# A change to a kernel

A Trainium2 kernel in raw Bass. Each change is traced through the code before it is run; then its result is given, and at the end why.

## The inputs

From the reference program:

~~~python
D_MODEL = 1024
BATCH = 1
SEQ = 256
DEPTH = 2
HEAD_DIM = 64
MLA_HEADS = 6
MLA_NOPE = 64
MLA_ROPE = 32
MLA_V = 64
MLA_Q_RANK = 256
MLA_KV_RANK = 128
ROPE_THETA = 10000.0
MLA_Q_BLOCK = 128
MOBA_HEADS = 6
MOBA_BLOCK = 256
MOBA_TOPK = 3
MOBA_Q_CHUNK = 32
DIL_PATTERNS = ((128, 1), (512, 4), (2048, 16))
DIL_GROUP_HEADS = 4
DIL_HEADS = DIL_GROUP_HEADS * len(DIL_PATTERNS)
N_ALIBI = DIL_HEADS + MOBA_HEADS
N_BRANCHES = 3
D_FF = 2816
NORM_EPS = 1e-6
NEG_INF = -1e30
MLA_IN = MLA_Q_RANK + MLA_KV_RANK + MLA_ROPE
MOBA_IN = 3 * MOBA_HEADS * HEAD_DIM
DIL_IN = 3 * DIL_HEADS * HEAD_DIM
GATE_IN = N_BRANCHES * D_MODEL
IN_COLS = MLA_IN + MOBA_IN + DIL_IN + GATE_IN
MLA_OUT = MLA_HEADS * MLA_V
MOBA_OUT = MOBA_HEADS * HEAD_DIM
DIL_OUT = DIL_GROUP_HEADS * HEAD_DIM
D_MIX = D_MODEL
FOX_HEADS = D_MIX // (4 * HEAD_DIM)
FOX_WIDTH = FOX_HEADS * HEAD_DIM
CONV_CH = D_MIX // 4
CONV_TAPS = 31
NSA_HEADS = D_MIX // (2 * HEAD_DIM)
NSA_WIDTH = NSA_HEADS * HEAD_DIM
def setup_inputs(seed=0):
    out = dict(first_inputs(seed))
    for name, value in second_inputs(seed + 1).items():
        if name != "x":
            out[name + "_2"] = value
    return out
def setup_inputs(seed=0):
    import zlib
    import numpy as np
    out = dict(_drawn_inputs(seed))
    spreads = {}
    factors = {'ffn1_norm': 7.964,
     'mix_norm': 8.0,
     'q_norm': 8.0,
     'kv_norm': 8.0,
     'ffn2_norm': 8.0,
     'final_norm': 5.236,
     'norm_g_2': 5.225,
     'conv_b_2': 5.202,
     'conv_ln_g_2': 8.0,
     'conv_ln_b_2': 8.0,
     'cmp_pe_k_2': 8.0,
     'cmp_pe_v_2': 3.525,
     'final_g_2': 2.736}
    for name, (base, spread) in spreads.items():
        noise = np.random.default_rng([zlib.crc32(name.encode()), seed]).standard_normal(out[name].shape)
        drawn = base * np.exp(spread * noise) if base else spread * noise
        out[name] = jnp.asarray(drawn.astype(out[name].dtype))
    for name, factor in factors.items():
        out[name] = (out[name] * factor).astype(out[name].dtype)
    return out
~~~

## The kernel

This version passes the check below. Parts that the changes do not touch are left out, as marked.

~~~python
from contextlib import ExitStack
import itertools
import math
import numpy as np
import concourse.bass as bass
from concourse import mybir
F = mybir.dt.float32
FR = mybir.dt.float32r
ALU = mybir.AluOpType
ACT = mybir.ActivationFunctionType
AX = mybir.AxisListType.X
DEPTH = 2
# ... lines 13 to 90 left out
T1_COLS, T2_COLS, T2_GAIN = 18 * 256, 1872, 2560
# ... lines 92 to 94 left out
class Engine:
    def __init__(self, sem):
        self.sem, self.count, self.todo, self.seen = sem, 0, [], {}
    def wait(self, *tokens):
        for tok in tokens:
            if tok is None:
# ... lines 101 to 104 left out
            sem, value = tok
            if self.seen.get(id(sem), 0) < value:
                self.seen[id(sem)] = value
                self.todo.append(lambda e, s=sem, v=value: e.wait_ge(s, v))
    def op(self, emit, *tokens, mark=True):
        self.wait(*tokens)
        if not mark:
            self.todo.append(emit)
            return None
        self.count += 1
        self.todo.append(lambda e: emit(e).then_inc(self.sem, 1))
        return self.sem, self.count
# ... lines 117 to 119 left out
class Ring:
    given = itertools.count(1)
    def __init__(self, items, at=None, free=None, age=None):
        self.items = list(items)
        self.at = list(range(len(self.items))) if at is None else at
        self.free = [None] * len(self.items) if free is None else free
        self.age = [0] * len(self.items) if age is None else age
# ... lines 127 to 132 left out
def weave(side, steps, main, main_steps):
    owed, n = 0.0, main_steps / steps
    for weight in side:
        owed += n * (1 if weight is None else weight)
        while owed >= 1:
            owed -= 1
            next(main, None)
    for _ in main:
# ... lines 141 to 147 left out
def pause(n):
    for _ in range(n):
        yield
def until(ready):
    while not ready():
        yield
def drain(gen):
    for _ in gen:
        pass
def build(nc, W, gains, qkg, cst, tab1, tab2, x_in, out, widths, tags):
    ctx = ExitStack()
    with ctx:
        made = {}
        def sb(name, shape, dt=F, c=ctx):
            made[name] = made.get(name, -1) + 1
            return c.enter_context(nc.sbuf_tensor(f"{name}_{made[name]}", shape, dt))
        sem = lambda name: ctx.enter_context(nc.semaphore(name))
        x = sb("x", [128, 2, 1024])
        hh = sb("hh", [128, 8, 256], FR)
        hl = sb("hl", [128, 8, 256], FR)
        raw = [sb(f"raw{i}", [128, CH]) for i in range(NRAW)]
        whi = [sb(f"whi{i}", [128, CH], FR) for i in range(NSPLIT)]
        wlo = [sb(f"wlo{i}", [128, CH], FR) for i in range(NSPLIT)]
        kc = sb("kc", [128, K_END])
        tab = sb("tab", [128, T1_COLS])
        wk = sb("wk", [128, 3072])
        half = sb("half", [128, 4])
        stat = sb("stat", [128, 256])
        mean1 = sb("mean1", [128, 128])
        rsb = sb("rsb", [128, 256])
        idr = sb("idr", [128, 128], FR)
        hide = sb("hide", [128, 128], FR)
        banks = [ctx.enter_context(nc.psum_tensor(f"bank{i}", [128, 512], F)) for i in range(8)]
# ... lines 181 to 183 left out
        pe, act, dve, pool, sp = (Engine(sem(n)) for n in ("s_pe", "s_act", "s_dve", "s_pool", "s_sp"))
        s_raw = [sem(f"s_raw{i}") for i in range(NRAW)]
        s_misc = [sem(f"s_misc{i}") for i in range(6)]
        dma_count = {}
        def load(dst, src, s, *tokens):
            sp.wait(*tokens)
            sp.todo.append(lambda e: e.dma_start(dst, src).then_inc(s, 16))
            dma_count[id(s)] = dma_count.get(id(s), 0) + 16
            return s, dma_count[id(s)]
        bank_free, bank_age = [None] * 8, [0] * 8
        MM, SB, TB, OB, WB, M2, O2, EB, S1, TT, XB = (
            Ring(banks, at, bank_free, bank_age)
            for at in ([0, 1, 2], [3, 4], [5, 6], [7], [0, 1, 2, 3, 4, 7], [0, 1], [7, 2], [0, 1, 4, 2, 7],
                       [3], [5], [6]))
        class Stream:
# ... lines 199 to 205 stand in the diff
                    c = self.asked
                    self.asked += 1
                    for f in self.also.pop(c, []):
                        f()
                    i = c % NRAW
                    self.landed[c] = load(raw[i][:, 0:widths[c]], W[c, :, 0:widths[c]], s_raw[i],
                                          self.raw_free.get(c - NRAW))
            def prepare(self, low=None):
                c = self.split
                self.split += 1
# ... lines 216 to 219 left out
                free = self.done_tok.get(c - NSPLIT)
                high = act.op(lambda e: e.activation(whi[i][:, 0:w], r[:, 0:w], ACT.Copy),
                              self.landed[c], free)
                if tags[c] in POOL_LOW and c % 3 == 0:
                    low = pool
                def later():
                    tok = (low or dve).op(lambda e: e.tensor_tensor(wlo[i][:, 0:w], r[:, 0:w],
                                                                    whi[i][:, 0:w].bitcast(F), ALU.subtract),
                                          self.landed[c], high, free)
                    self.parts[c] = [high, tok]
# ... lines 230 to 237 stand in the diff
                    self.prepare(low)
                    self.lows()
                    n -= 1
            def next(self, tag):
                c = self.at
                assert tags[c] == tag, (tags[c], tag, c)
                self.at += 1
                self.lows()
                while self.split < c + NSPLIT and self.split in self.landed and (
# ... lines 247 to 253 stand in the diff
                return c, whi[i], wlo[i], self.parts[c]
            def done(self, c, tok):
                self.done_tok[c] = tok
                if tags[c] in WHOLE:
                    self.raw_free[c] = tok
                    self.fetch()
        st = Stream()
        def mm3(dst, a, b, start, stop, *tokens, mark=False):
            (ah, al), (bh, bl) = a, b
# ... lines 263 to 281 left out
        def tt(eng, dst, a, b, o, *tokens):
            return eng.op(lambda e: e.tensor_tensor(dst, a, b, o), *tokens)
        def ts(eng, dst, a, s1, s2, o1, o2, *tokens):
            if s2 is None:
# ... lines 286 to 290 left out
        def parts_of(hi, lo, src, *tokens):
            h = a_copy(hi, src, *tokens)
            return h, tt(dve, lo, src, hi.bitcast(F), ALU.subtract, h, *tokens)
        def at_tile(a_ready, t, k):
            if isinstance(a_ready, dict):
                return [a_ready[t, k // 4]] if t is not None else [a_ready[0, k // 4], a_ready[1, k // 4]]
            return a_ready
        def row_group(tag, nk, per, w, a, a_ready, take, hold=1, norm=None, ring=None, fine=False):
            ring = ring or MM
            got = [ring.take() for _ in range(2)]
            k = 0
            while k < nk:
                held = []
                for _ in range(hold):
                    held.append((k, min(per, nk - k), st.next(tag)))
                    k += per
                for t in range(2):
                    for n_, (k0, n, (c, ch, cl, ready)) in enumerate(held):
# ... lines 309 to 317 left out
                        if t == 1:
                            st.done(c, tok)
                            if len(held) > 1:
                                st.ahead(1)
                    if k >= nk:
                        ring.give(got[t][0], take(t, got[t][1], tok))
                    if t == 0:
                        st.lows()
# ... lines 326 to 329 left out
        def col_tile(tag, dst, nk, a, a_ready, *tokens):
            c, ch, cl, ready = st.next(tag)
            for k in range(nk):
# ... lines 333 to 335 left out
                if k == nk // 2 - 1:
                    st.lows()
                    yield None
            st.done(c, tok)
            yield tok
        def col_pair(tag, a, a_ready, take, ring=None):
            ring = ring or MM
            i, bank, free = ring.take()
            for n in range(2):
                for tok in col_tile(tag, bank[:, n * 256:(n + 1) * 256], 8, a, a_ready, free):
                    if tok is None or n == 0:
# ... lines 347 to 349 left out
        x_tok = [[None, None], [None, None]]
        def out_rows(tag, nk, a, a_ready, scale, after, order=None, ring=None):
            ring = ring or WB
            got = [ring.take() for _ in range(4)]
            lhs = a if callable(a) else lambda k, t: [p[:, k, t * 128:(t + 1) * 128] for p in a]
            held = HELD
            def block(t, at, ck):
                c, ch, cl, ready = ck
                k = order[at] if order else at
                for n in range(2):
                    _, bank, free = got[2 * t + n]
# ... lines 361 to 365 left out
            def add(t, tok):
                by, by_tok = scale(t)
                for n in range(2):
                    i, bank, _ = got[2 * t + n]
                    xs = x[:, t, n * 512:(n + 1) * 512]
                    x_tok[t][n] = stt(xs, bank[:, :], by, xs, ALU.mult, ALU.add, tok, by_tok, x_tok[t][n])
                    ring.give(i, x_tok[t][n])
                    after.first(t, n)
            for k in range(nk - held):
                ck = st.next(tag)
                block(0, k, ck)
                st.lows()
                st.done(ck[0], block(1, k, ck))
                yield
            cks = [st.next(tag) for _ in range(held)]
# ... lines 381 to 385 left out
            for n, ck in enumerate(cks):
                tok = block(1, nk - held + n, ck)
                st.done(ck[0], tok)
                if n == 1:
                    after.second(0)
                if n < held - 1:
                    st.ahead(1)
            add(1, tok)
        def mean_square(col, t, src, scratch, *tokens):
            ss = [stat[:, col + i:col + i + 1] for i in range(2)]
            for h in range(2):
                hs = slice(h * 512, (h + 1) * 512)
                a = a_fn(scratch[:, t, hs], src[:, t, hs], ACT.Square, *tokens, accum_out=ss[h])
# ... lines 399 to 403 left out
        class Norm:
            count = 0
            xn_free = [None, None]
            def __init__(self, gains=1):
                self.n, self.gains = Norm.count, gains
                Norm.count += gains
# ... lines 410 to 416 left out
            def first(self, t, h):
                self.row[t][h] = x_tok[t][h]
            def turn(self, t, n):
                i, bank, free = TB.take()
                for k in range(4):
                    src = x[:, t, (n * 4 + k) * 128:(n * 4 + k + 1) * 128]
                    tok = tr(bank[:, k * 128:(k + 1) * 128], src, self.row[t][n], free, mark=(k == 3))
                if self.gains == 2:
                    g, g_tok = both_gains, both_tok
                else:
                    g, g_tok = kc[:, K_GAIN + self.n * 8:K_GAIN + (self.n + 1) * 8], kc_tok
                each = [(bank[:, k * 128:(k + 1) * 128], g[:, n * 4 + k:n * 4 + k + 1],
                         *(z[:, n * 4 + k, t * 128:(t + 1) * 128] for z in (hh, hl))) for k in range(4)]
                for src, gk, hi, lo in each:
                    high = a_scaled(hi, src, gk, tok, g_tok)
                for src, gk, hi, lo in each:
                    low = stt(lo, src, gk, hi.bitcast(F), ALU.mult, ALU.subtract, high, g_tok)
                TB.give(i, low)
                self.ready[t, n] = low
                self.turned = tok
            def squares(self, t):
                if self.gains == 1:
                    self.spreads(t)
                    return
                if t == 1:
                    self.spreads(0)
                s1 = [stat[:, self.col(t) + 4 + h:self.col(t) + 5 + h] for h in range(2)]
                for h in range(2):
                    hs = slice(h * 512, (h + 1) * 512)
# ... lines 446 to 452 stand in the diff
                if self.gains == 2:
                    self.spreads(1)
            def spreads(self, t):
                Norm.xn_free[t], ss, v = mean_square(self.col(t), t, x, xn, x_tok[t], Norm.xn_free[t])
                if self.gains == 1:
                    r = inverse_root(self.rs(t), ss, v)
                else:
                    s1 = [stat[:, self.col(t) + 4 + h:self.col(t) + 5 + h] for h in range(2)]
                    b = tt(pool, s1[0], s1[0], s1[1], ALU.add, self.first_ms[t])
                    r1 = inverse_root(s1[1], s1[0], b)
                    for _ in range(2):
# ... lines 464 to 466 left out
                    self.kept = self.kept + [(t, s1[1], r1)] if t else [(t, s1[1], r1)]
                b = ts(pool, self.rs_half(t), self.rs(t), 0.5, 1.0, ALU.mult, ALU.mult, r)
                self.rs_tok[t] = b
            def second(self, t):
                for n in range(2):
                    self.turn(t, n)
                self.squares(t)
            def keep(self):
                for t, r1, r1_tok in self.kept:
                    d = v_scaled(x[:, t, :], x[:, t, :], r1, r1_tok, x_tok[t], Norm.xn_free[t])
                    x_tok[t] = [d, d]
# ... lines 478 to 486 left out
        class Last:
            def __init__(self):
                self.n = Norm.count
                Norm.count += 1
            def first(self, t, h):
                n, g = self.n, tab[:, T2_GAIN + 1024:T2_GAIN + 2048]
                col = (2 * n + t) * 6
                hs = slice(h * 512, (h + 1) * 512)
                a_fn(xn[:, t, hs], x[:, t, hs], ACT.Square, x_tok[t][h], Norm.xn_free[t],
# ... lines 496 to 498 left out
                a = act.sem, act.count
# ... lines 500 to 503 left out
                for q in range(2):
                    qs = slice(q * 512, (q + 1) * 512)
                    x_tok[t][q] = stt(x[:, t, qs], x[:, t, qs], rs, g[:, qs], ALU.mult, ALU.mult, b, tab2_tok, a)
                Last.done = load(out[t * 128:(t + 1) * 128, :], x[:, t, :], s_misc[3], x_tok[t])
            def second(self, t):
                return
        def h_last():
            return pe.sem, pe.count
        def ffn(norm, after):
            with ExitStack() as c:
                gh = sb("gh", [128, FF_T, 256], FR, c)
                gl = sb("gl", [128, FF_T, 256], FR, c)
                low_tok = [[] for _ in range(FF_T)]
                rows = wk[:, 2048:3072].rearrange("p (t n) -> p t n", t=2)
                silu, both, turned_tok = [None, None], [None, None], [region[0], region[0]]
                def turn_rows(k0, m):
                    for t in range(2):
# ... lines 521 to 526 left out
                        _, low = parts_of(gh[:, k0:k0 + m, tsl], gl[:, k0:k0 + m, tsl],
                                          bank[:, 0:m * 128].rearrange("p (k n) -> p k n", k=m), tok, region[0])
# ... lines 529 to 552 left out
                region[0] = h_last()
                yield
        region = [None]
        class Att:
# ... lines 557 to 590 left out
            def turn(self, u):
                u["pslot"], pt, pfree = self.p.take()
                u["pt"] = pt
                u["got"] = []
                for g in range(0, u["n"], 4):
                    m = min(4, u["n"] - g)
                    i, bank, free = TB.take()
                    for k in range(m):
                        tok = tr(bank[:, k * 128:(k + 1) * 128], u["buf"][:, (g + k) * 128:(g + k + 1) * 128],
                                 u["exp"], free, mark=(k == m - 1))
                    self.n += 1
                    f = v_copy if self.n % 2 else a_copy
                    d = f(pt[:, g * 128:(g + m) * 128], bank[:, 0:m * 128], tok, pfree)
                    TB.give(i, d)
                    u["got"].append(d)
                self.s.give(u["slot"], tok)
            def values(self, u):
                g = u["group"]
                if g["at"] == 0:
                    g["o"] = OB.take()
                i, bank, free = g["o"]
                o = bank[:, u["col"]:u["col"] + 64]
                for k in range(u["n"]):
                    tok = mm(o, u["pt"][:, k * 128:(k + 1) * 128], u["v"][k], k == 0, k == u["n"] - 1,
                             u["got"], free, u["ready"], mark=(k == u["n"] - 1))
                self.p.give(u["pslot"], tok)
                g["at"] += 1
                if g["at"] == g["size"]:
                    OB.give(i, g["finish"](bank, tok, self.later))
            def run(self, units):
                n = len(units)
                for i in range(n + self.lag + 1):
                    due, self.later2, self.later = self.later2, self.later, []
                    steps = 0
                    if 0 <= i - self.lag < n:
                        self.turn(units[i - self.lag])
                        steps += 1
                    if 0 <= i - self.lag - 1 < n:
                        self.values(units[i - self.lag - 1])
# ... lines 630 to 638 left out
        def attend(kind, make_units, width):
            yield from Att([h_last(), (dve.sem, dve.count)], width).run(make_units(kind))
        def mixer1(norm, l, after):
            with ExitStack() as c:
                base = region[0]
                qT = sb("qT", [96, 6, 256], F, c)
                kT = sb("kT", [96, 6, 256], F, c)
                vml = sb("vml", [128, 2, 384], F, c)
                vmo = sb("vmo", [128, 2, 384], F, c)
                vdi = sb("vdi", [128, 2, 768], F, c)
                qk = sb("qk", [128, 18, 256], F, c)
                aT = sb("aT", [128, 2, 384], F, c)
                sts = sb("sts", [128, 160], F, c)
                c2 = ExitStack()
                qtm = sb("qtm", [128, 2, 576], F, c2)
                ktm = sb("ktm", [128, 2, 576], F, c2)
                a1 = sb("a1", [128, 2, 416], F, c2)
                ch_ = sb("ch_", [128, 3, 256], FR, c2)
                cl_ = sb("cl_", [128, 3, 256], FR, c2)
                gq = sb("gq", [128, 384], F, c2)
# ... lines 659 to 693 left out
                for _ in range(3):
                    next(first_vdi)
                c_ready = []
                for t in range(2):
# ... lines 698 to 701 left out
                    _, low = parts_of(ch_[:, :, t * 128:(t + 1) * 128], cl_[:, :, t * 128:(t + 1) * 128],
# ... lines 703 to 781 left out
                bh = sb("bh", [128, 8, 256], FR, c)
                bl = sb("bl", [128, 8, 256], FR, c)
                gates = sb("gates", [128, 2, 3, 1024], F, c)
# ... lines 785 to 788 left out
                def group(size, kt0, den_tok, den):
# ... lines 790 to 793 left out
                    def finish(bank, tok, later, t=None):
# ... lines 795 to 800 left out
                        def turn():
                            i, tb, free = TB.take()
                            for k in range(nt):
                                tk = tr(tb[:, k * 128:(k + 1) * 128], aT[:, slot, k * 128:(k + 1) * 128], d, free,
                                        mark=(k == nt - 1))
                            aT_free[slot] = tk
                            tsl = slice(g["t"] * 128, (g["t"] + 1) * 128)
                            _, low = parts_of(bh[:, kt0:kt0 + nt, tsl], bl[:, kt0:kt0 + nt, tsl],
                                              tb[:, 0:w].rearrange("p (k n) -> p k n", k=nt), tk, freed)
                            TB.give(i, low)
                            br_ready[kt0 // 3].append(low)
                        later.append(turn)
# ... lines 813 to 816 left out
                def make_units(kind):
                    units = []
                    for t in range(2):
# ... lines 820 to 827 left out
                        for h in range(H_):
# ... lines 829 to 834 left out
                            elif kind == "moba":
                                b0 = 64 * (h % 2)
                                bk = [([(0, nkey, [(qk[b0:b0 + 64, h // 2, tsl],
                                                    qk[b0:b0 + 64, 3 + h // 2, 0:nkey])])],
                                       tab[:, (12 + h) * 256 + lo_:(13 + h) * 256])]
# ... lines 840 to 842 left out
                            else:
# ... lines 844 to 846 left out
                                for gs in sets:
# ... lines 848 to 852 left out
                                    tb_ = tab[:, h * 768:(h + 1) * 768].rearrange("p (g n) -> p g n", g=3)
# ... lines 854 to 880 left out
                def gated(hf, b, t, bank, tok):
                    hs = slice(hf * 512, hf * 512 + 512)
                    g = gates[:, t, b, hs]
                    if b == 0:
                        m_tok[hf, t] = stt(m[:, t, hs], g, 1.0, bank[:, :], ALU.add, ALU.mult, tok, gate_tok[t, 2 * b + hf],
# ... lines 886 to 889 left out
                    m_tok[hf, t] = tt(pool, m[:, t, hs], m[:, t, hs], z, ALU.add, p, m_tok[hf, t])
                    tmp.give(i, m_tok[hf, t])
                    return p
                def turn_merged(hf):
                    lows = []
                    for t in range(2):
# ... lines 896 to 901 left out
                        _, low = parts_of(hh[:, hf * 4:hf * 4 + 4, tsl], hl[:, hf * 4:hf * 4 + 4, tsl],
                                          bank[:, :].rearrange("p (k n) -> p k n", k=4), tok, h_free)
                        TB.give(i, low)
                        lows.append(low)
                    merged[hf * 4:hf * 4 + 4] = [dict(enumerate(lows))] * 4
                    return tok
                def branches():
                    got = {}
                    for hf, c4 in BRANCH_BLOCKS:
                        c_, wh, wl, ready = st.next("branch")
                        for j in range(2):
# ... lines 913 to 925 left out
                            if j == 0:
                                st.lows()
                        st.done(c_, tok)
# ... lines 929 to 932 left out
                for _ in range(2):
# ... lines 934 to 939 left out
                for _ in range(3):
# ... lines 941 to 944 left out
                region[0] = h_last()
# ... lines 946 to 948 left out
        def limited(gen, n):
            for _ in range(n):
                got = next(gen, "end")
                if got == "end":
                    return
                yield got
        nm_at = [0]
        nmt = sb("nmt", [128, 128])
        def nm_pair():
# ... lines 958 to 991 stand in the diff
            par = tab[:, T2_PAR + l * PW_COLS:T2_PAR + (l + 1) * PW_COLS]
            tri = tab[:, T2_TRI:T2_TRI + 512].rearrange("p (t n) -> p t n", t=2)
            bd = tab[0:120, T2_BD:T2_BD + 512].rearrange("p (h d) -> p h d", d=64)
            rep = tab[0:15, T2_R:T2_R + 120]
            (ntm, n3, qTh, qTl, kTh, kTl, fqh, fql, fkh, fkl, xT2, hidr, bl32, hid, kcv, kch, kcl, vbd, yp, cv, glu,
             rgn, rgf, rgc, fa, fb, ls, cumh, cuml, oc, oa, ysh, ysl, sm, cw, ntmp, zero) = T.values()
            H = (hh, hl)
            toks = {}
            def pair_parts(high, low, src, *tokens):
# ... lines 1001 to 1004 left out
                for g in range(2):
                    p = slice(64 * g, 64 * g + 64)
                    lo = tt(dve, low[p, :, g, :], src[p], high[p, :, g, :].bitcast(F), ALU.subtract, hi[g], *tokens)
# ... lines 1008 to 1017 left out
            def conv_in(n):
                yt = stt(yp[:, n, 30:286], glu[:, n, 1, :], 1.0, glu[:, n, 0, :], ALU.add, ALU.mult, toks["tanh"], base)
                toks["glu_read"] = yt
                w = par[:, PW_TAPS + n * 31:PW_TAPS + (n + 1) * 31]
                return cv[:, n, 0, :], w, par[:, PW_B + n:PW_B + n + 1], yt
            def conv():
                got = [conv_in(n) for n in range(2)]
                s = [None, None]
                for j in range(31):
                    for n, (acc, w, bias, yt) in enumerate(got):
                        y = yp[:, n, j:j + 256]
                        if j == 0:
                            s[n] = ts(dve, acc, y, w[:, 0:1], bias, ALU.mult, ALU.add, yt, zero, base, tab2_tok)
# ... lines 1031 to 1076 left out
            def with_taps(gen, n):
                for w in gen:
                    for _ in range(n):
# ... lines 1080 to 1106 left out
            def decay():
# ... lines 1108 to 1119 left out
                d6 = tt(dve, ls[:, :, 0:16].rearrange("p t (n h) -> p t n h", n=4), z4, az4, ALU.subtract, d5, e3,
                        zero, base)
                yield from pause(3)
                i, bank, free = XB.take()
                for t in range(2):
                    tok = mm(bank[:, 0:256], ls[:, t, :], tri[:, t, :], t == 0, t == 1, d6, free, mark=(t == 1))
                cp = parts_of(cumh[:, :], cuml[:, :], bank[:, 0:256], tok, base)
                XB.give(i, cp[1])
                yield
                ch32 = cumh[:, :].bitcast(F)
# ... lines 1130 to 1143 left out
            def turn_n():
                toks["nT"] = {}
                for t in range(2):
                    for n in range(2):
# ... lines 1148 to 1154 left out
                        if n == 0:
                            h = a_fn(qTh[:, :, tsl], src, ACT.Copy, tok, base, scale=-0.125)
                            d = stt(qTl[:, :, tsl], src, -0.125, qTh[:, :, tsl].bitcast(F), ALU.mult, ALU.subtract,
                                    h, tok, base)
                        else:
                            h, d = pair_parts(kTh[:, :, :, tsl], kTl[:, :, :, tsl], src, tok, zero, base)
# ... lines 1161 to 1163 left out
            def tiles():
                def take_fqk(n):
                    def f(bank, tok):
# ... lines 1167 to 1171 left out
                        else:
                            toks["fk"] = list(pair_parts(fkh[:, :, :, :], fkl[:, :, :, :], v, d, zero, base))
# ... lines 1174 to 1176 left out
                for kv in range(2):
                    for q in range(4):
                        c_, wr, _, ready = st.next("cmp")
# ... lines 1180 to 1184 left out
                        st.done(c_, tok)
# ... lines 1186 to 1210 left out
            def conv_out():
                yield from until(lambda: "cgs" in toks)
                for n in range(2):
                    z = ts(dve, cv[:, n, 0, :], cv[:, n, 0, :], par[:, PW_G + n:PW_G + n + 1],
                           par[:, PW_LB + n:PW_LB + n + 1], ALU.mult, ALU.add, toks["ln"])
                e = a_fn(cv[:, :, 1, :], cv[:, :, 0, :], ACT.Tanh, z, scale=0.5)
                yield from pause(2)
                d = stt(cv[:, :, 1, :], cv[:, :, 1, :], 1.0, cv[:, :, 0, :], ALU.add, ALU.mult, e)
                _, ylow = parts_of(ysh[:, :, :], ysl[:, :, :], cv[:, :, 1, :], d, base)
                yield from pause(3)
                yield from until(lambda: len(blocks) <= 2)
                c_, wh, wl, ready = st.next("pw")
# ... lines 1223 to 1229 left out
                st.done(c_, tok)
                tmp = cv[:, :, 0, :]
# ... lines 1232 to 1234 left out
                _, low = parts_of(ysh[:, :, :], ysl[:, :, :], tmp, d)
                yield from pause(2)
# ... lines 1237 to 1267 left out
            def nsa_pairs(t, br):
                den, last = 80 + 32 * t + 16 * (br - 1), {}
                g = {"left": 4, "finish": fin_nsa(t, br, den, last), "last": last}
                for h in range(4):
                    nkey, tsl = 128 * (t + 1), slice(t * 128, (t + 1) * 128)
                    qh, ql = (z[:, h, tsl] for z in (qTh, qTl))
                    kh, kl = (z[:, br - 1, :, 0:nkey] for z in (kTh, kTl))
# ... lines 1275 to 1280 left out
            def fox_pairs(t):
                den, last = 144 + 16 * t, {}
                g = {"left": 2, "finish": fin_fox(t, den, last), "last": last}
                for j in range(2):
                    nkey, tsl = 128 * (t + 1), slice(t * 128, (t + 1) * 128)
                    qh, ql = (z[:, j, tsl] for z in (fqh, fql))
                    kh, kl = (z[:, j, :, 0:nkey] for z in (fkh, fkl))
# ... lines 1288 to 1315 left out
            def turn(u):
                m = 2 * (u["t"] + 1)
                u["pi"], pt, pfree = pring.take()
                u["pt"] = pt
                i, bank, free = TT.take()
                for k in range(m):
                    tok = tr(bank[:, k * 128:(k + 1) * 128], u["buf"][:, k * 128:(k + 1) * 128], u["exp"], free,
                             mark=(k == m - 1))
                turned_n[0] += 1
                f = v_copy if turned_n[0] % 3 == 0 else a_copy
                u["got"] = f(pt[:, 0:m * 128], bank[:, 0:m * 128], tok, pfree)
                TT.give(i, u["got"])
                sring.give(u["i"], tok)
            def values(u):
                g, n = u["group"], u["t"] + 1
                if "o" not in g:
                    g["o"] = O2.take()
                i, bank, free = g["o"]
                for q in range(2):
                    for k in range(n):
                        tok = mm(bank[:, u["col"][q]:u["col"][q] + 64],
                                 u["pt"][:, (q * n + k) * 128:(q * n + k + 1) * 128], u["v"][q][k], k == 0, k == n - 1,
                                 u["got"], free, u["v_ready"], mark=(q == 1 and k == n - 1))
                pring.give(u["pi"], tok)
                toks["v_read"] = tok
                g["left"] -= 1
                if not g["left"]:
                    O2.give(i, g["finish"](bank, tok))
            kct = []
            def compressed():
                yield from until(lambda: "hid" in toks)
                i, src, tok = toks["hid"]
                c = math.sqrt(2 / math.pi)
                yield
                e = a_fn(hidr[:, :, :], src, ACT.Square, tok, base)
                yield from pause(2)
                d = ts(dve, hidr[:, :, :], hidr[:, :, :], 0.044715 * c, c, ALU.mult, ALU.add, e)
                d = tt(dve, hidr[:, :, :], hidr[:, :, :], src, ALU.mult, d)
                yield from pause(4)
                e = a_fn(hidr[:, :, :], hidr[:, :, :], ACT.Tanh, d)
# ... lines 1356 to 1362 stand in the diff
                        tok = tr(bank[:, (2 * kv + k) * 30:(2 * kv + k + 1) * 30],
# ... lines 1364 to 1370 stand in the diff
                    for g in range(2):
                        for k in range(2):
                            tok = mm(bank[0:15, kv * 128 + g * 64:kv * 128 + (g + 1) * 64],
                                     hid[:, kv, k * 30 + g * 15:k * 30 + (g + 1) * 15], w2[:, k, :],
                                     k == 0, k == 1, hid_tok, free, tab2_tok, mark=(kv == 1 and g == 1 and k == 1))
                d = v_copy(kcv[:, :, :], bank[0:15, 0:256].rearrange("p (a b) -> p a b", a=2), tok, base)
                XB.give(i, d)
                yield from pause(2)
                kc3 = kcv[:, 0, :].rearrange("p (g d) -> p g d", g=2)
                cc = kc[0:15, K_COSC:K_COSC + 8].unsqueeze(1).broadcast_to([15, 2, 8])
                sc = kc[0:15, K_SINC:K_SINC + 8].unsqueeze(1).broadcast_to([15, 2, 8])
                mt = [sm[0:15, 320 + q * 16:320 + (q + 1) * 16].rearrange("p (g d) -> p g d", g=2) for q in range(4)]
                v1, v2 = kc3[:, :, 0:8], kc3[:, :, 8:16]
                r = [tt(pool, mt[0], v1, cc, ALU.mult, d, base), tt(pool, mt[1], v2, sc, ALU.mult, d, base),
                     tt(pool, mt[2], v1, sc, ALU.mult, d, base), tt(pool, mt[3], v2, cc, ALU.mult, d, base)]
                r1 = tt(pool, v1, mt[0], mt[1], ALU.subtract, r)
                r2 = tt(pool, v2, mt[2], mt[3], ALU.add, r, r1)
                yield from pause(5)
                i, bank, free = XB.take()
                tok = tr(bank[:, 0:15], kcv[:, 0, :], r2, free, mark=True)
# ... lines 1391 to 1397 stand in the diff
                    vb = tt(dve, vbd[:, 4 * g:4 * g + 4, :],
                            bank[0:120, g * 64:(g + 1) * 64].unsqueeze(1).broadcast_to([120, 4, 64]),
                            bd[:, 4 * g:4 * g + 4, :], ALU.mult, tok, base)
                XB.give(i, vb)
                yield from pause(3)
                s0 = [cw[:, t, 0:120] for t in range(2)]
                s3 = [z.rearrange("p (h n) -> p h n", n=15) for z in s0]
                d1, d3, e1, d7, d8 = [], [], [], [], []
                for t in range(2):
                    cm = kc[:, K_CM + t * 15:K_CM + (t + 1) * 15].unsqueeze(1).broadcast_to([128, 4, 15])
                    i, bank, free = XB.take()
                    for h in range(4):
                        q2, k2 = ([z[:, h, t * 128:(t + 1) * 128] for z in (qTh, qTl)],
                                  [z[:, :, :].rearrange("p g n -> p (g n)") for z in (kch, kcl)])
# ... lines 1412 to 1416 left out
                    yield from pause(3)
# ... lines 1418 to 1424 left out
                yield from pause(2)
# ... lines 1426 to 1438 left out
                yield from pause(3)
                for t in range(2):
                    yield from until(lambda: t in acc_tok)
                    i, bank, free = XB.take()
                    tok = mm(bank[:, :], cw[0:120, 2 + t, :], vbd[:, :, :].rearrange("p h d -> p (h d)"), True, True,
# ... lines 1444 to 1447 left out
                    yield from pause(3)
            def layer_norm():
                yield from pause(2)
                i, bank, free = O2.take()
                for n in range(2):
                    tok = mm(bank[:, 0:256], mean1[:, :], cv[:, n, 0, :], n == 0, n == 1, toks["conv"], free,
                             mark=(n == 1))
                d = tt(dve, cv[:, :, 0, :], cv[:, :, 0, :], bank[:, 0:256].unsqueeze(1).broadcast_to([128, 2, 256]),
# ... lines 1456 to 1458 left out
                q = a_fn(cv[:, :, 1, :], cv[:, :, 0, :], ACT.Square, d, base)
                yield from pause(3)
                i, bank, free = O2.take()
                for t in range(2):
                    for n in range(2):
                        tok = mm(bank[:, t:t + 1], cv[:, n, 1, t * 128:(t + 1) * 128], mean1[:, 0:1], n == 0, n == 1,
# ... lines 1465 to 1469 left out
                yield from pause(3)
# ... lines 1471 to 1474 left out
                e = tt(dve, cv[:, :, 0, :], cv[:, :, 0, :], bank[:, 0:256].unsqueeze(1).broadcast_to([128, 2, 256]),
# ... lines 1476 to 1481 left out
            def nsa_out(t):
                yield from until(lambda: parts_in[t] == 3 and parts_in[1] >= 2 and ("ng", t) in toks)
                yield from pause(2 - 2 * t)
# ... lines 1485 to 1487 left out
                yield from pause(2)
# ... lines 1489 to 1492 left out
                _, low = parts_of(qTh[:, :, tsl], qTl[:, :, tsl], bank[:, :].rearrange("p (k n) -> p k n", k=4), tok,
# ... lines 1494 to 1497 left out
            def fox_out():
                lows = []
# ... lines 1500 to 1504 left out
                yield from pause(2)
# ... lines 1506 to 1510 left out
                _, low = parts_of(fqh[:, :, :], fql[:, :, :], bank[:, :].rearrange("p (k n) -> p k n", k=2), tok, read)
                O2.give(i, low)
                yield from pause(2)
# ... lines 1514 to 1525 left out
            for _ in range(4):
# ... lines 1527 to 1531 left out
            free_w = [h_last(), (dve.sem, dve.count)]
# ... lines 1533 to 1538 left out
            owed, main_left = [0.0], [True]
            def tick():
                owed[0] += 22 / 54
                while owed[0] >= 1 and main_left[0]:
                    owed[0] -= 1
                    main_left[0] = next(main, "end") != "end"
                for z in sides:
                    next(z, None)
                if not main_left[0] and owed[0] >= 1.2 and blocks and mixed[OUT2[4 - len(blocks)]]:
                    owed[0] = 0.0
# ... lines 1549 to 1570 stand in the diff
            while blocks:
                for z in sides:
                    next(z, None)
                if mixed[OUT2[4 - len(blocks)]]:
                    blocks.pop()
                    next(ending)
            for z in sides:
                drain(z)
            mixed[4:8] = [nsa_low] * 4
            next(ending)
            drain(finale)
            yield from ending
            region[0] = h_last()
# ... lines 1584 to 1586 left out
        x_tok = [[load(x[:, 0, :], x_in[0:128, :], s_misc[4])] * 2, None]
        st.fetch(2)
        x_tok[1] = [load(x[:, 1, :], x_in[128:256, :], s_misc[2])] * 2
        st.fetch()
# ... lines 1591 to 1598 left out
        for n in range(2):
            cur.turn(0, n)
            st.prepare()
            st.lows()
# ... lines 1603 to 1606 left out
        for l in range(DEPTH):
            nxt = Norm()
            if l == 0:
                for n in range(6):
                    ts_ = slice(n * T1_COLS // 6, (n + 1) * T1_COLS // 6)
                    def piece(ts_=ts_):
                        tab_at[0] = load(tab[:, ts_], tab1[:, ts_], s_misc[5])
                    st.also[20 + 7 * n] = [piece]
            run_phase(ffn(cur, nxt))
            tab_tok = tab_at[0]
            if l == 0:
                dve.wait(kc_tok)
                act.wait(kc_tok)
            cur, nxt = nxt, Norm()
            run_phase(mixer1(cur, l, nxt))
# ... lines 1622 to 1627 stand in the diff
                        tab_at[0] = load(tab[:, ts_], tab2[:, ts_], s_misc[5], done)
                    st.also[st.asked + 16 + 7 * n] = [piece]
                for n in range(2):
                    def piece(n=n):
                        tab_at[0] = load(tab[:, T2_GAIN + n * 1024:T2_GAIN + (n + 1) * 1024], gains[n], s_misc[5], done)
                    st.also[st.asked + 37 + 7 * n] = [piece]
# ... lines 1634 to 1640 stand in the diff
            cur = nxt
        sp.wait(Last.done)
        assert st.at == len(widths)
        block = ctx.enter_context(nc.Block())
        @block.sync
        def _(e):
            sp.run(e)
        @block.gpsimd
        def _(e):
            pool.run(e)
        @block.scalar
        def _(e):
            act.run(e)
        @block.vector
        def _(e):
            dve.run(e)
        @block.tensor
        def _(e):
# ... lines 1659 to 1661 left out
def constants():
# ... lines 1663 to 1676 left out
    for (c, s), tab in (((K_COS, K_SIN), rot(10000.0, 32, pos)), ((K_COS2, K_SIN2), rot(500000.0, 16, pos))):
        for at, a in zip((c, s), tab):
# ... lines 1679 to 1698 left out
    for h in range(4):
        for g, (ok, _) in enumerate(((dist <= 128, 1), (dist % 4 == 0, 4), (dist % 16 == 0, 16))):
# ... lines 1701 to 1711 left out
def params(inp, l):
    p = np.zeros((128, PW_COLS), np.float32)
    p[:, PW_TAPS:PW_TAPS + 62] = inp["conv_w_2"][l].reshape(31, 2, 128).transpose(2, 1, 0).reshape(128, 62)
    for at, name in ((PW_B, "conv_b_2"), (PW_G, "conv_ln_g_2"), (PW_LB, "conv_ln_b_2")):
        p[:, at:at + 2] = inp[name][l].reshape(2, 128).T
    for at, name in ((PW_PEK, "cmp_pe_k_2"), (PW_PEV, "cmp_pe_v_2")):
        p[:, at:at + 16] = inp[name][l].reshape(16, 128).T
# ... lines 1719 to 1722 left out
def kernel(**inputs):
# ... lines 1724 to 1727 left out
    widths = [sum(p[4] for p in pieces) for _, pieces in plan]
    W = np.zeros((len(plan), 128, CH), np.float32)
    for c, (_, pieces) in enumerate(plan):
# ... lines 1731 to 1738 left out
    for n, (name, l) in enumerate(GAINS):
        kc[:, K_GAIN + n * 8:K_GAIN + (n + 1) * 8] = (inp[name] if l is None else inp[name][l]).reshape(8, 128).T
# ... lines 1741 to 1747 left out
    aps = {k: nc.dram_tensor(k, v.shape, F, kind="ExternalInput").ap() for k, v in arrays.items()}
    out = nc.dram_tensor("out", (256, 1024), F, kind="ExternalOutput").ap()
    build(nc, **aps, out=out, widths=widths, tags=[t for t, _ in plan])
    r = run_bass_kernel_spmd(nc, [arrays], core_ids=[0])
    return r.results[0]["out"].reshape(1, 256, 1024)
~~~

## The check

Each version is built for the chip and then run in the instruction-level simulator with its race detector on. The run must end, and the outputs must be finite and agree with the reference within bounds. A version can fail by a data race, a semaphore race, a deadlock, NaN or inf, wrong values, a read of memory that it has not written, or a refusal by the build. The simulator fills memory that was never written with NaN and refuses most reads of bytes that still belong to an earlier tile. The race detector takes semaphore waits and drains, with what follows from them, as order. Queue order serves between TensorE's matmuls and transposes, except in the row-tile case below; on another engine it does not order a compute instruction's write after an earlier compute instruction's read, whatever the distance. It also counts as data races, when nothing orders them, two engines on one PSUM bank and 32-partition quadrant, reads included; two matmuls from different row tiles of one tiling mode into one bank and quadrant; and two Pool instructions in which different Q7 cores both read or both write the same 16 partitions, the cores being counted from each operand's start partition. A wait on an engine's compute instruction covers its earlier compute instructions. Most reads of SBUF or PSUM bytes last written under another tensor's name are refused, padding included.

## Change 1, to the kernel above

~~~diff
--- before.py
+++ after.py
@@ -199,7 +199,7 @@
             def __init__(self):
                 self.at = self.split = self.asked = 0
                 self.landed, self.parts, self.done_tok, self.raw_free = {}, {}, {}, {}
-                self.owed, self.also = [], {}
+                self.owed, self.also, self.kept = [], {}, 0
             def fetch(self, first=NRAW):
                 while self.asked < min(len(widths), first) or (
                         self.asked < len(widths) and self.asked - NRAW in self.raw_free):
@@ -230,8 +230,8 @@
                     self.raw_free[c] = [high, tok]
                     self.fetch()
                 self.owed.append(later)
-            def lows(self):
-                while self.owed:
+            def lows(self, kept=None):
+                while len(self.owed) > (self.kept if kept is None else kept):
                     self.owed.pop(0)()
             def ahead(self, n, low=None):
                 while n and self.split in self.landed and self.split - NSPLIT in self.done_tok:
@@ -247,7 +247,7 @@
                         self.split < NSPLIT or self.split - NSPLIT in self.done_tok):
                     self.prepare()
                 if c not in self.parts:
-                    self.lows()
+                    self.lows(0)
                 if tag in WHOLE:
                     return c, raw[c % NRAW], None, self.parts[c]
                 i = c % NSPLIT
@@ -446,7 +446,7 @@
                     a1 = a_fn(xn[:, t, hs], x[:, t, hs], ACT.Square, x_tok[t][h], Norm.xn_free[t], accum_out=s1[h])
                 for h in range(2):
                     hs = slice(h * 512, (h + 1) * 512)
-                    x_tok[t][h] = tt(pool, x[:, t, hs], x[:, t, hs], tab[:, T2_GAIN + h * 512:T2_GAIN + (h + 1) * 512],
+                    x_tok[t][h] = tt(dve if t else pool, x[:, t, hs], x[:, t, hs], tab[:, T2_GAIN + h * 512:T2_GAIN + (h + 1) * 512],
                                      ALU.mult, a1, self.turned, tab_at[0])
                 self.first_ms[t] = a1
             def late(self):
@@ -958,34 +958,48 @@
             i = nm_at[0] % 64
             nm_at[0] += 1
             return nmt[:, 2 * i:2 * i + 2]
-        def mixer2_tiles():
-            base = region[0]
+        def zeroed_tiles(base):
+            Z = {
+                "kTh": sb("kTh", [128, 2, 2, 256], FR),
+                "kTl": sb("kTl", [128, 2, 2, 256], FR),
+                "fkh": sb("fkh", [128, 2, 2, 256], FR),
+                "fkl": sb("fkl", [128, 2, 2, 256], FR),
+                "kch": sb("kch", [128, 2, 16], FR),
+                "kcl": sb("kcl", [128, 2, 16], FR),
+                "yp": sb("yp", [128, 2, 286]),
+                "ls": sb("ls", [128, 2, 128]),
+            }
+            Z["zero"] = []
+            def clear():
+                Z["zero"] += [pool.op(lambda e, z=z: e.memset(z, 0.0), base)
+                              for z in (Z["kTh"][:, :, :, :].bitcast(F), Z["kTl"][:, :, :, :].bitcast(F),
+                                        Z["kch"][:, :, :].bitcast(F), Z["kcl"][:, :, :].bitcast(F), Z["ls"][:, :, :],
+                                        Z["fkh"][:, :, :, :].bitcast(F), Z["fkl"][:, :, :, :].bitcast(F),
+                                        Z["yp"][:, :, 0:30])]
+            return Z, clear
+        def mixer2_tiles(Z):
             new = lambda name, shape, dt=F: sb(name, shape, dt)
             T = {
                 "ntm": new("ntm", [128, 2, 1024]), "n3": new("n3", [128, 2, 284]),
                 "qTh": new("qTh", [128, 4, 256], FR), "qTl": new("qTl", [128, 4, 256], FR),
-                "kTh": new("kTh", [128, 2, 2, 256], FR), "kTl": new("kTl", [128, 2, 2, 256], FR),
+                "kTh": Z["kTh"], "kTl": Z["kTl"],
                 "fqh": new("fqh", [128, 2, 256], FR), "fql": new("fql", [128, 2, 256], FR),
-                "fkh": new("fkh", [128, 2, 2, 256], FR), "fkl": new("fkl", [128, 2, 2, 256], FR),
+                "fkh": Z["fkh"], "fkl": Z["fkl"],
                 "xT2": new("xT2", [128, 2, 2, 128]), "hidr": new("hidr", [30, 2, 256]),
                 "bl32": new("bl32", [128, 2, 480]), "hid": new("hid", [128, 2, 60]),
-                "kcv": new("kcv", [15, 2, 128]), "kch": new("kch", [128, 2, 16], FR),
-                "kcl": new("kcl", [128, 2, 16], FR), "vbd": new("vbd", [120, 8, 64]),
-                "yp": new("yp", [128, 2, 286]), "cv": new("cv", [128, 2, 2, 256]),
+                "kcv": new("kcv", [15, 2, 128]), "kch": Z["kch"],
+                "kcl": Z["kcl"], "vbd": new("vbd", [120, 8, 64]),
+                "yp": Z["yp"], "cv": new("cv", [128, 2, 2, 256]),
                 "glu": new("glu", [128, 2, 2, 256]), "rgn": new("rgn", [128, 2, 512]),
                 "rgf": new("rgf", [128, 2, 256]), "rgc": new("rgc", [128, 2, 256]),
                 "fa": new("fa", [128, 2, 256], FR), "fb": new("fb", [128, 2, 2, 256], FR),
-                "ls": new("ls", [128, 2, 128]), "cumh": new("cumh", [128, 256], FR),
+                "ls": Z["ls"], "cumh": new("cumh", [128, 256], FR),
                 "cuml": new("cuml", [128, 256]), "oc": new("oc", [128, 2, 512]),
                 "oa": new("oa", [128, 2, 256]), "ysh": new("ysh", [128, 2, 256], FR),
                 "ysl": new("ysl", [128, 2, 256], FR), "sm": new("sm", [128, 400]),
                 "cw": new("cw", [128, 4, 128]), "ntmp": tab[:, 2048:2560],
             }
-            T["zero"] = [pool.op(lambda e, z=z: e.memset(z, 0.0), base)
-                         for z in (T["kTh"][:, :, :, :].bitcast(F), T["kTl"][:, :, :, :].bitcast(F),
-                                   T["kch"][:, :, :].bitcast(F), T["kcl"][:, :, :].bitcast(F), T["ls"][:, :, :],
-                                   T["fkh"][:, :, :, :].bitcast(F), T["fkl"][:, :, :, :].bitcast(F),
-                                   T["yp"][:, :, 0:30])]
+            T["zero"] = Z["zero"]
             return T
         def mixer2(norm, l, after, T):
             base = region[0]
@@ -1356,7 +1370,7 @@
                 yield from pause(3)
                 toks["gelu"] = stt(hidr[:, :, :], hidr[:, :, :], 1.0, src, ALU.add, ALU.mult, e)
                 M2.give(i, toks["gelu"])
-                yield from pause(4)
+                yield from pause(5)
                 i, bank, free = XB.take()
                 for kv in range(2):
                     for k in range(2):
@@ -1364,7 +1378,7 @@
                                  hidr[:, kv, k * 128:(k + 1) * 128], toks["gelu"], free, mark=(kv == 1 and k == 1))
                 hid_tok = v_scaled(hid[:, :, :], bank[:, 0:120].rearrange("p (a b) -> p a b", a=2), 0.5, tok, base)
                 XB.give(i, hid_tok)
-                yield from pause(3)
+                yield from pause(4)
                 i, bank, free = XB.take()
                 for kv in range(2):
                     w2 = par[:, (PW_W2K, PW_W2V)[kv]:(PW_W2K, PW_W2V)[kv] + 128].rearrange("p (k d) -> p k d", k=2)
@@ -1391,7 +1405,7 @@
                 kct.extend(pair_parts(kch[:, :, 0:15].unsqueeze(1), kcl[:, :, 0:15].unsqueeze(1),
                                       bank[:, 0:15].unsqueeze(1), tok, zero, base))
                 XB.give(i, kct[1])
-                yield from pause(3)
+                yield from pause(5)
                 i, bank, free = XB.take()
                 tok = mm(bank[0:120, 0:128], rep, kcv[:, 1, :], True, True, d, free, mark=True)
                 for g in range(2):
@@ -1549,22 +1563,23 @@
                     blocks.pop()
                     next(ending)
             blocks = [0] * 4
+            st.kept = 1
             todo = iter_chain(nsa_pairs(0, 1), nsa_pairs(0, 2), nsa_pairs(1, 1), fox_pairs(0), fox_pairs(1),
                               nsa_pairs(1, 2))
             n, at_pair = 20, []
             for i in range(n + 3):
                 late[0] = not main_left[0]
+                if 0 <= i - 2 < n:
+                    turn(at_pair[i - 2])
+                if 0 <= i - 3 < n:
+                    values(at_pair[i - 3])
                 if i < n:
                     at_pair.append(next(todo))
                     scores(at_pair[i])
+                for _ in range(3 if i < n else 2):
                     tick()
-                if 0 <= i - 2 < n:
-                    turn(at_pair[i - 2])
-                tick()
-                if 0 <= i - 3 < n:
-                    values(at_pair[i - 3])
-                tick()
                 yield
+            st.kept = 0
             Norm.xn_free = [toks["v_read"]] * 2
             next(finale)
             drain(main)
@@ -1622,6 +1637,8 @@
             cur, nxt = nxt, Norm(gains=1 + (l == DEPTH - 1))
             if l == DEPTH - 1:
                 done = dve.sem, dve.count
+                Z, clear = zeroed_tiles([region[0], done, (act.sem, act.count)])
+                st.also[st.asked + 27] = [clear]
                 for n in range(3):
                     ts_ = slice(n * T2_COLS // 3, (n + 1) * T2_COLS // 3)
                     def piece(ts_=ts_):
@@ -1634,7 +1651,7 @@
             run_phase(ffn(cur, nxt))
             tab2_tok = tab_at[0]
             cur = nxt
-        tiles2 = mixer2_tiles()
+        tiles2 = mixer2_tiles(Z)
         for l in range(DEPTH):
             nxt = Last() if l == DEPTH - 1 else Norm()
             run_phase(mixer2(cur, l, nxt, tiles2))
~~~

### Trace

1. Hunks in order.
 - `Stream` gains `kept`; `lows(kept)` may leave owed `wlo` subtractions unissued; `next` flushes with `lows(0)`.
 - `squares`: the `x[:, 1, hs]` gain multiply moves from Pool to VectorE.
 - `zeroed_tiles` allocates kTh, kTl, fkh, fkl, kch, kcl, yp, ls before the last ffn; `clear` issues their eight memsets. `mixer2_tiles(Z)` reuses them.
 - `compressed`: pauses 4→5, 3→4, 3→5.
 - Pair loop: `turn` and `values` come before `scores`, ticks grouped after; `st.kept = 1` around the loop.
 - Driver: `Z, clear`, with `st.also[st.asked + 27] = [clear]`.

2. `kept`. Could `next(c)` hand out a chunk whose low part was never issued? For every chunk that is split, `parts[c]` is written only inside `later`. With one entry left in `owed`, `if c not in self.parts: self.lows(0)` pops everything before `return c, whi[i], wlo[i], self.parts[c]`. Example: chunks 10 and 11 prepared, `lows()` pops 10 and leaves 11; `next` for 11 finds no parts and pops it. The missing token cannot occur.

3. Does the held entry starve the loader? The load of c needs `raw_free[c - NRAW]`, set in `later` of c-NRAW or in `done` for WHOLE tags. Chunk c-NRAW went through `next` before c, so its `later` ran and called `fetch`. The load of c is therefore issued in time. Slot reuse: `later` carries its own `free`, `high` and `landed`, and the raw slot is released only by `[high, tok]`. A delayed subtraction still precedes the reload of `raw[i]`. A matmul cannot read the old `wlo`, since it waits on `ready`, which includes `tok`. This change moves issue times only.

4. The VectorE multiply. Operands are x and tab, both fp32 in SBUF starting at partition 0, so legal and in one quadrant. Waits are `a1, self.turned, tab_at[0]`. `a1` is the second Square on ScalarE, so it covers the first, and both waited on `x_tok[t][h]`; the earlier VectorE write of x is ordered by that chain, not by queue order. For t = 1, `second(1)` runs `turn(1, 0)` and `turn(1, 1)` first, so `self.turned` covers the transposes that read x. The result goes into `x_tok[1][h]`, which `mean_square` takes. Token form is the same for either engine. The Trainium skill (DVE page) warns that the drain does not secure a same-engine read after write; here semaphores stand in between.

5. Z space. kTh, kTl, fkh, fkl are 2·2·256·4 = 4096 B each, 16384; kch and kcl 128 each; yp 2288; ls 1024: 19952 B. During ffn, gh + gl, with the FF_T = 22 that D_FF gives, are 2·22528 = 45056, so 65008 B. mixer1's late layout is qT and kT 12288, vml and vmo 6144, vdi 6144, qk 18432, aT 3072, sts 640, bh and bl 16384, gates 24576: 87680 B. That fit in the same area. The mixer2 set has the same members as before. Space suffices.

6. Memsets against mixer1's bytes. Z takes offsets 0 to about 19952: qT, kT, vml, vmo, part of vdi, if freed space is reused from the bottom. `base` is `[region[0], done, (act.sem, act.count)]`, taken after `run_phase(mixer1)`. It covers PE up to the end of mixer1 and every VectorE and ScalarE instruction then issued. Pool's own earlier accesses? Queue order would not do, but the results of the Pool adds printed in `gated` are consumed by PE in `turn_merged`, and PE's final instruction is waited on; that gives a semaphore chain for those adds. The lines that fill qT and kT are left out, so no more is claimed there.

7. gh and gl move up by about 19952, so gl now ends at about 65008 rather than 45056 and reaches sts, bh, bl and about the first 1904 B of gates. Is `region[0]` alone enough for these? bh and bl are PE operands. sts feeds the attention finish whose aT result PE transposes. gates are read in `gated`; `m_tok` passes through the Pool add and the transposes in `turn_merged`, then through PE's output matmuls before `region[0] = h_last()`. Each reader precedes that PE token by semaphores; `parts_of(gh..., region[0])` therefore orders both writers.

8. When does `clear` run? Keys: +16, +23, +30 for tab2, +37, +44 for gains, +27 for clear; no key is overwritten. `squares` in that ffn uses the gains loaded at +37, so +27 has already been asked. `Z["zero"]` is the same list object that grows by `+=`, and `T["zero"] = Z["zero"]` keeps last place in the dict, so `T.values()` unpacks in the old order. Readers still take it: `pair_parts(..., zero, base)`, and the j == 0 tap has `yt, zero, base`. Names are right: the memset writes under the very tensors later read. Pool deadlock: `base` holds only counts already issued, so no cycle.

9. Pair loop. i = 0: scores 0, three ticks. i = 2: turn 0, scores 2, ticks. i = 3: turn 1, values 0, scores 3. i = 20: turn 18, values 17, two ticks; i = 22: values 19, two ticks. Tick counts equal the old ones. sring: before, scores(i) took a slot while i-1 and i-2 were held; now turn(i-2) gives first, so demand falls from 3 to 2. pring: turn still takes before values gives, unchanged.

10. Do `turn` or `values` now run before their tokens exist? `u["exp"]` comes from scores two trips earlier, `u["got"]` from the previous trip's turn. The finishers run up to two ticks earlier than before; their bodies are left out, so any token they need from main cannot be tested.

11. O2 is banks 7 and 2. A group opens at its first values and gives at its last, and ticks still fall three per trip between (two from i = 20), so pressure from the side generators hardly changes. Every bank handover carries its free token; the order of turn and values adds no unguarded access.

12. Pauses: `compressed` comes four steps later. Could `drain(z)` spin on an `until` in another generator? The order of `sides` is left out. The loop has about 60 ticks, plus the `while blocks` loop, so four steps look affordable. "pw" against the output chunks is still fixed by `len(blocks) <= 2`.

13. Weighing. Riskiest new access: the early Pool memsets over mixer1's bytes, closed by `zeroed_tiles([region[0], done, (act.sem, act.count)])`. No printed line shows a failure; what remains is hidden finishers and the order of the side generators. The forecast is a pass.

Verdict before the run: it passes the check (chance of passing: 80 in 100).

### Result

The version passed the check. It also gave the right result on a Trainium2 chip.

## Why change 1 passed

A near version read memory that it had not written, or went out of bounds:

~~~text
RuntimeError: Attempt to read data for sbuf tensor yp_0 (id: 79) accessed memory that's potentially conflicting with
  - vmo_1 (line 163, 
~~~

From that version to this one:

~~~diff
--- before.py
+++ after.py
@@ -1639,5 +1639,5 @@
                 done = dve.sem, dve.count
                 Z, clear = zeroed_tiles([region[0], done, (act.sem, act.count)])
-                st.also[st.asked + 30] = [clear]
+                st.also[st.asked + 27] = [clear]
                 for n in range(3):
                     ts_ = slice(n * T2_COLS // 3, (n + 1) * T2_COLS // 3)
~~~

The easiest place to break is the dictionary key that schedules the memsets. `st.also` holds one list per chunk number, and a plain assignment replaces what was there. `st.also[st.asked + 27] = [clear]` is followed, with `asked` unchanged, by `st.also[st.asked + 16 + 7 * n] = [piece]` for n = 0, 1, 2, which is +16, +23, +30, and by +37 and +44 for the gains. 27 is none of these, so `fetch` pops `clear` and all eight memsets are issued.

The near version used +30. The piece with n = 2 replaced `[clear]`, so no memset was issued and `Z["zero"]` stayed empty. `conv_in` writes only `yp[:, n, 30:286]`, so columns 0:30 kept older bytes. The message names `yp_0` against `vmo_1`. By the printed shapes, yp starts 16640 B into the area and vmo covers 15360 to 18432, which agrees. The reading instruction is not named; likely it is the j == 0 tap over `yp[:, n, j:j + 256]`.

That most reads of bytes last written under another tensor's name are refused is the check's rule; the lost memset follows from the code. What the near version would do on a chip: not run.

The trace in hindsight. The forecast was right. Step 8 decided it: it listed +16, +23, +30, +37, +44 and +27 and found that "no key is overwritten", which is exactly what fails at +30. It also checked that `Z["zero"]` stays one list and that the names match. 

Step 13 named the order of the memsets after mixer1 as the riskiest point; the near run shows that the key was the more fragile line. Step 6 rested on left-out lines for Pool's earlier accesses, step 10 on the unseen finishers and step 12 on the unseen order of `sides`. The pass settles those three for the simulator, and the right result on the chip agrees.

To carry over. When a change schedules a one-off clear through a table keyed by a computed index, list every key that later assignments give and check that none replaces it; then check that the bytes only the clear writes, such as padding, are still written under the new tensor's name before the first read.
